# A change to a kernel

A Trainium2 kernel in Tile. Each change is traced through the code before it is run; then its result is given, and at the end why.

## The inputs

From the reference program:

~~~python
D_MODEL = 1024
BATCH = 1
SEQ = 1024
DEPTH = 1
EPS = 1e-6
POOL_WINDOWS = (2, 4, 8, 16)
N_POOL_GROUPS = len(POOL_WINDOWS)
POOL_WIDTH = D_MODEL // 2
POOL_GC = POOL_WIDTH // N_POOL_GROUPS
HEAD_DIM = 64
N_Q_HEADS = (D_MODEL // 2) // HEAD_DIM
N_KV_HEADS = 2
GROUP = N_Q_HEADS // N_KV_HEADS
ATTN_WIDTH = N_Q_HEADS * HEAD_DIM
KV_WIDTH = N_KV_HEADS * HEAD_DIM
WINDOW = 128
BLOCK = 128
NEG_INF = -1e30
ROPE_THETA = 500000.0
ROT_DIM = HEAD_DIM // 4
N_BRANCHES = 2
GATE_WIDTH = N_BRANCHES * D_MODEL
IN_SPLITS = (POOL_WIDTH, POOL_WIDTH + ATTN_WIDTH, POOL_WIDTH + ATTN_WIDTH + KV_WIDTH,
             POOL_WIDTH + ATTN_WIDTH + 2 * KV_WIDTH)
IN_WIDTH = POOL_WIDTH + ATTN_WIDTH + 2 * KV_WIDTH + GATE_WIDTH
D_FF = 4 * D_MODEL
kernel_name = "hybrid_pool_swa_sink_gated_block"
_drawn_inputs = setup_inputs
def setup_inputs(seed: int = 0) -> dict:
    key = jax.random.key(seed)
    ks = jax.random.split(key, 16)
    nrm = jax.random.normal
    f32 = jnp.float32
    def gain(k):
        return 1.0 + 0.1 * nrm(k, (DEPTH, D_MODEL), f32)
    return {
        "x": nrm(ks[0], (BATCH, SEQ, D_MODEL), f32),
        "g_mix_pre": gain(ks[1]),
        "w_in": nrm(ks[2], (DEPTH, D_MODEL, IN_WIDTH), f32) * D_MODEL ** -0.5,
        "b_in": 0.02 * nrm(ks[3], (DEPTH, IN_WIDTH), f32),
        "w_pool": nrm(ks[4], (DEPTH, N_POOL_GROUPS, POOL_GC, POOL_GC), f32) * POOL_GC ** -0.5,
        "pool_scale": 1.0 + 0.1 * nrm(ks[5], (DEPTH, POOL_WIDTH), f32),
        "attn_sinks": 0.5 * nrm(ks[6], (DEPTH, N_Q_HEADS), f32),
        "w_branch_pool": nrm(ks[7], (DEPTH, POOL_WIDTH, D_MODEL), f32) * POOL_WIDTH ** -0.5,
        "w_branch_attn": nrm(ks[8], (DEPTH, ATTN_WIDTH, D_MODEL), f32) * ATTN_WIDTH ** -0.5,
        "w_out": nrm(ks[9], (DEPTH, D_MODEL, D_MODEL), f32) * D_MODEL ** -0.5,
        "g_mix_post": gain(ks[10]),
        "g_mlp_pre": gain(ks[11]),
        "w_up": nrm(ks[12], (DEPTH, D_MODEL, D_FF), f32) * D_MODEL ** -0.5,
        "w_down": nrm(ks[13], (DEPTH, D_FF, D_MODEL), f32) * D_FF ** -0.5,
        "g_mlp_post": gain(ks[14]),
    }
def setup_inputs(seed=0):
    import zlib
    import numpy as np
    out = dict(_drawn_inputs(seed))
    spreads = {}
    factors = {'b_in': 3.3, 'attn_sinks': 8.0}
    for name, (base, spread) in spreads.items():
        noise = np.random.default_rng([zlib.crc32(name.encode()), seed]).standard_normal(out[name].shape)
        drawn = base * np.exp(spread * noise) if base else spread * noise
        out[name] = __import__('jax').numpy.asarray(drawn.astype(out[name].dtype))
    for name, factor in factors.items():
        out[name] = (out[name] * factor).astype(out[name].dtype)
    return out
~~~

## The kernel

This version passes the check below. Parts that the changes do not touch are left out, as marked.

~~~python
import numpy as np
from contextlib import ExitStack, nullcontext
import concourse.bass as bass
import concourse.tile as tile
from concourse import mybir
from concourse._compat import with_exitstack
F32 = mybir.dt.float32
F32R = mybir.dt.float32r
AF = mybir.ActivationFunctionType
ALU = mybir.AluOpType
AX = mybir.AxisListType
P = 128
S = 1024
# ... lines 14 to 24 left out
NF = F // P
# ... lines 26 to 40 left out
def block_kernel(ctx: ExitStack, tc, xt, x, consts, vecs, sinks, b_qkv, g_post, g_mlp, g_mlp_post,
# ... lines 42 to 53 left out
    def nm(s):
        cnt[0] += 1
        return f"{s}_{cnt[0]}"
    def stage(shape):
        return st.tile([P] + shape, F32, tag="st", name=nm("st"))
# ... lines 59 to 62 left out
    ga_ = ctx.enter_context(tc.tile_pool(name="ga", bufs=6))
    ap_pool = tc.tile_pool(name="ap", bufs=1)
    ap_ = ap_pool.__enter__()
    def at(tag, bufs, shape, dt=F32):
        return ap_.tile([P] + shape, dt, tag=tag, name=nm(tag), bufs=bufs)
    def bank(tag, shape=None):
        return psum["pool"].tile([P] + (shape or [512]), F32, tag=tag, name=nm(tag), bufs=psum["bufs"][tag])
    def small(n=8, tag="sm"):
        return sp.tile([P, n], F32, tag=tag, name=nm(tag))
    def flat(t):
        return t.rearrange("p a b -> p (a b)")
    def f32(ap):
        return ap.bitcast(F32)
    def split(hi, lo, src, eng=dve, first=None):
        if first is None:
            act.copy(hi, src)
        else:
            first.tensor_copy(hi, src)
        return eng.tensor_tensor(lo, src, f32(hi), ALU.subtract)
# ... lines 82 to 138 left out
    xpool = tc.tile_pool(name="xp", bufs=16, side="right", reuse_waits="tile")
# ... lines 140 to 169 left out
    for k in range(NK):
# ... lines 171 to 190 left out
        q = wslot([2, 512]) if k < 6 else ga_.tile([P, 2, 512], F32R, tag="ga", name=nm("wq"))
        if k % 2 == 0:
            wkv.append(ga_.tile([P, 2, 2, 256], F32R, tag="ga", name=nm("wkv")))
# ... lines 194 to 303 left out
    def score(n, g):
# ... lines 305 to 309 left out
        s4 = scores[n][:, :, 2 * g:2 * g + 2, :]
# ... lines 311 to 321 left out
    def score_prev(n, g):
        s4, other = prev.pop((n, g))
# ... lines 324 to 343 left out
    def attend_t(n):
        s8 = scores.pop(n)
        pt = [at("s4", 4, [NH, P], F32R) for _ in range(2)]
        bs = bank("sc", [2, 4, P])
# ... lines 348 to 403 left out
    class Pairs:
# ... lines 405 to 415 left out
        def operand(self, p, i):
            r0, r1_ = self.raw[2 * p], self.raw.get(2 * p + 1)
            if i in (5, 6, 3):
                if p not in self.sums:
                    self.sums[p] = ga_.tile([P, 2, 4, P], F32, tag="ga", name=nm("ws"))
                    dve.tensor_tensor(self.sums[p][:, 0], r1_[:, :4], r1_[:, 4:], ALU.add)
                src, s2 = self.sums[p][:, 0], self.sums[p][:, 1]
# ... lines 423 to 442 left out
            t = self.sums[p] = ga_.tile([P, 2, 4, P], F32, tag="ga", name=nm("ws"))
# ... lines 444 to 457 left out
        def mm(self, b, p, i, kts=range(4), after=False):
# ... lines 459 to 502 left out
        def rest(self, p, f1, b6, b7, b5, done=(), then=None, b4=None):
# ... lines 504 to 535 left out
        return ga_.tile([P] + shape, F32R, tag="ga", name=nm("ar"))
    def half(p, i):
        if i == 1:
            gt.f0[p] = ga_.tile([P, S], F32, tag="ga", name=nm("f0"))
# ... lines 540 to 562 left out
    def wb_mm(gi):
        whi, wlo = wb[gi]
        t = ga_.tile([P, D], F32, tag="ga", name=nm("wt"))
        bs = [bank("mm") for _ in range(2)]
# ... lines 567 to 579 left out
    def others():
# ... lines 581 to 601 left out
        steps = [(p, i) for p in spilled + (6, 7) for i in (1, 2)]
        for j, (p, i) in enumerate(steps[:16]):
# ... lines 604 to 607 left out
            if i == 1:
                gt.load(2 * steps[j + 4][0])
# ... lines 610 to 631 left out
    def chain_steps(gis):
        for gi in gis:
            f, step = chains[gi]
            w = WINDOWS[gi]
            if gi % 2 == 0:
                t = g32([S])
            elif 2 * step < w:
                t = ga_.tile([P, S], F32, tag="ga", name=nm("t"))
            elif gi == 1:
# ... lines 641 to 643 left out
            dve.tensor_tensor(t[:, step:], f[:, step:], f[:, :S - step], ALU.add)
            dve.tensor_copy(t[:, :step], f[:, :step])
            if step == 1:
                chain_u.append((gi, f))
            chains[gi] = t, 2 * step
# ... lines 649 to 655 left out
    def pool_diff(gi):
        w, (t, step) = WINDOWS[gi], chains.pop(gi)
        dve.scalar_tensor_tensor(t[:, :w - 1], t[:, :w - 1], 1.0 * w, cst[:, C_CNT:C_CNT + w - 1], ALU.mult, ALU.mult)
        nc.gpsimd.dma_start(t, u_dram[gi], accum_op=ALU.add)
        pool_raw[gi] = t
    def pool_split(gi, tile_):
        hi, lo = ysp[gi] = [flat(tile_([2, 512])) for _ in range(2)]
# ... lines 663 to 665 left out
    def gate_first(f, b):
        act.copy(f, b)
# ... lines 668 to 679 left out
    def gate_close_third(m, f, b):
        act.copy(f[:, :512], b)
        gate_close(m, f)
    def gate_result():
        return flat(yy.tile([P, 2, 512], F32, tag="y", name=nm("z")))
# ... lines 685 to 687 left out
    def load_x(kt, place):
        for k in (kt, 4 + kt):
            t = place()
            nc.sync.dma_start(t, xt[k])
            raw_x.setdefault(kt, []).append(t)
# ... lines 693 to 702 left out
    def split_gate(kt, place):
        for names, src in zip((("T1", "T3"), ("T4", "T2")), raw_x.pop(kt)):
            hi, lo = place(), place()
            split(flat(hi), flat(lo), src)
            for i, n in enumerate(names):
                gt.X[n][kt] = hi[:, i, :], lo[:, i, :]
    for kt in range(4):
        for n, (k, th) in (("B11", (kt, 0)), ("B21", (4 + kt, 0)), ("B22", (4 + kt, 1))):
            gt.X[n][kt] = xs_[k][th]
    LOW, HIGH = range(4), range(4, 8)
    with tc.manual_schedule(engines={mybir.EngineType.PE, mybir.EngineType.DVE, mybir.EngineType.Activation}):
# ... lines 714 to 737 left out
        wps = stage([4, P])
# ... lines 739 to 752 left out
        split(wpt[:, 0], wpt[:, 1], wps)
        wpts.append(wpt)
        fill(3.7)
        for n in range(NT):
# ... lines 757 to 796 left out
            fill({5: 2.0, 6: 2.6, 7: 0.0}.get(n, 0.6))
            if n + 3 < NT:
                post_qkv(n + 3)
            if n == 4:
                load_x(0, lambda: at("qkv", 3, [S]))
                gt.load(16, at("qkv", 3, [NK, P]))
# ... lines 803 to 819 left out
    psum["pool"] = ctx.enter_context(tc.tile_pool(name="ps", bufs=4, space=bass.MemoryType.PSUM,
                                                reuse_waits="tile"))
    psum["bufs"] = {"at": 4, "mm": 4}
    gp_pool = tc.tile_pool(name="gp", bufs=17, reuse_waits="tile")
    gp = gp_pool.__enter__()
    def g32(shape):
        return gp.tile([P] + shape, F32, tag="g", name=nm("g"))
    def gr(shape):
        return gp.tile([P] + shape, F32R, tag="g", name=nm("gr"))
    def g_place():
        return g32([S])
    def load_f0(p):
        f = gt.f0[p] = ga_.tile([P, S], F32, tag="ga", name=nm("f0")) if 1 <= p <= 7 else g32([S])
        nc.sync.dma_start(f, f_spill(p))
        if p not in (6, 7):
            nc.gpsimd.dma_start(f[:, :512], f_spill(p)[:, 512:], accum_op=ALU.add)
    def xp_tile(shape):
        return xp.tile([P] + shape, F32R, tag="x", name=nm("wx"))
    def load_pair_of(p):
        gt.load(2 * p)
        gt.load(2 * p + 1, xp.tile([P, NK, P], F32, tag="x", name=nm("r1")) if p < 6 and p % 2 == 0 else g32([NK, P]))
    with tc.manual_schedule(engines={mybir.EngineType.PE, mybir.EngineType.DVE, mybir.EngineType.Activation,
                                     mybir.EngineType.SP}):
        load_x(1, g_place)
        load_x(2, g_place)
        gt.m1(6, bank("mm"), ga_.tile([P, S], F32, tag="ga", name=nm("f0")))
        gt.split37(8, wslot)
        gt.split56(8, wslot)
        gt.m1(7, bank("mm"), ga_.tile([P, S], F32, tag="ga", name=nm("f0")))
# ... lines 849 to 859 left out
        held = g32([2, 512])
        b3 = {p: bank("at") for p in (8, 9)}
        gt.mm(b3[8], 8, 3)
        act.copy(held[:, 0, :], b3[8])
        gt.operand(9, 4)
        gt.mm(b3[9], 9, 3)
        act.copy(held[:, 1, :], b3[9])
        split_gate(1, lambda: gr([2, 512]))
        load_x(3, lambda: flat(yy.tile([P, 2, 512], F32, tag="y", name=nm("xr"))))
        scale_gate(2)
        act.activation(warm, r1[:, :1], AF.Sigmoid)
        late_banks = {(p, i): bank(t) for p, i, t in ((8, 6, "mm"), (8, 7, "mm"), (8, 5, "at"), (8, 4, "at"),
                                                      (9, 6, "mm"), (9, 7, "mm"), (9, 5, "at"), (9, 4, "at"))}
# ... lines 873 to 890 left out
    def early_sums(p):
        f1 = f1s[p] = gate_result()
        u2, v7 = gt.f0[p][:, 512:], f1[:, :512]
# ... lines 894 to 898 left out
        dve.tensor_tensor(f1[:, 512:], v7, b5, ALU.add)
# ... lines 900 to 909 left out
    def attn_hi(name, o, tile_):
        attn[name] = hi, _ = tile_([2, 512]), tile_([2, 512])
        act.copy(flat(hi), flat(attn_raw[o]))
    def attn_lo(name, o):
        hi, lo = attn[name]
        dve.tensor_tensor(flat(lo), flat(attn_raw[o]), flat(f32(hi)), ALU.subtract)
# ... lines 916 to 920 left out
    def attn_diff(o, other):
        t = attn_raw[o]
        act.activation(flat(t), flat(t), AF.Identity, scale=-1.0)
        nc.gpsimd.dma_start(t, attn_src(*other), accum_op=ALU.add)
    def attn_sum(dst, a, b):
        d, a, b = (flat(attn_raw[o]) for o in (dst, a, b))
# ... lines 927 to 933 left out
    MANUAL = {mybir.EngineType.PE, mybir.EngineType.DVE, mybir.EngineType.Activation,
              mybir.EngineType.Pool}
    V, U = slice(512, 1024), slice(0, 512)
    with tc.manual_schedule(engines=MANUAL):
# ... lines 938 to 942 left out
        gt.mm(gt.chain[0], 0, 6, after=True)
        act.copy(gt.f0[0][:, V], gt.chain[0])
        gt.split56(1, xp_tile)
        gt.m5(0, bank("at"))
# ... lines 947 to 949 left out
        gt.mm(gt.chain[0], 0, 7, after=True)
        gt.split37(1, wslot)
        for p in range(1, 7):
# ... lines 953 to 957 left out
            chain_steps(STEPS.get(p, ()))
# ... lines 959 to 961 left out
            f0, f1 = gt.f0.pop(p - 1), gate_result()
            act.copy(f1[:, V], b)
            dve.tensor_tensor(f1[:, V], f1[:, V], e, ALU.add)
# ... lines 965 to 969 left out
            act.copy(gt.f0[p][:, V], c)
# ... lines 971 to 976 left out
            act.copy(f1[:, U], b)
            dve.tensor_tensor(f1, f1, rb, ALU.mult)
# ... lines 979 to 984 left out
            gate_sigmoid(2 * p - 1, f1)
            dve.tensor_tensor(f0, f0, rb, ALU.mult)
            if p == 6:
                attn_hi("B11", (0, 0), yp_tile)
            gt.split37(p + 1, wslot)
            gate_sigmoid(2 * p - 2, f0)
            gt.m5(p, bank("at"))
# ... lines 992 to 996 left out
            if p == 6:
                attn_lo("B11", (0, 0))
                attn_diff((0, 0), (1, 0))
    def gate_load(m):
        t = g32([S])
# ... lines 1002 to 1005 left out
    def ba_load(p):
        t = ba_raw[p] = stage([NK, P])
        nc.sync.dma_start(t[:, :4], w_ba[2 * p])
        nc.sync.dma_start(t[:, 4:6], w_ba[2 * p + 1][:, 2:])
    def ba_sum(p):
        q = ba_sums[p] = stage([NK, P])
        nc.sync.dma_start(flat(q), s_dram[p])
# ... lines 1013 to 1015 left out
    def ba_put(p, items, hi, lo):
        for j, i in enumerate(items):
            ba_w[p, i] = tuple(t[:, 2 * j:2 * j + 2] for t in (hi, lo))
    def ba_split(p):
        for a, b, items in ((0, 4, (1, 2)), (4, 6, (4,))):
            t = wslot([2, b - a, P])
            split(flat(t[:, 0]), flat(t[:, 1]), flat(ba_raw[p][:, a:b]))
            ba_put(p, items, t[:, 0], t[:, 1])
    def ba_sums_hi(p):
        hi = wslot([NK, P])
        act.copy(flat(hi), flat(ba_sums[p]))
        ba_sums[p] = ba_sums[p], hi
    def ba_sums_lo(p):
        q, hi = ba_sums.pop(p)
        lo = wslot([NK, P])
        dve.tensor_tensor(flat(lo), flat(q), flat(f32(hi)), ALU.subtract)
        ba_put(p, (5, 6, 3, 7), hi, lo)
    def ba_mm(b, p, i, after=False):
        w, xo = ba_w.pop((p, i)), attn[OPERAND[i]]
        for kt in range(2):
            for j, (wh, xh) in enumerate(PASSES):
                pe.matmul(b, w[wh][:, kt, :], xo[xh][:, kt, :], start=not after and kt == 0 and j == 0,
                          stop=kt == 1 and j == 2, skip_group_check=after)
    def ba_m1(p):
        ba_first[p], ba_chain[p] = bank("at"), bank("mm")
        ba_mm(ba_first[p], p, 1)
        act.copy(ba_chain[p], ba_first[p])
    def ba_m2(p):
        b, z = ba_first.pop(p), ba_z[p][0]
        ba_mm(b, p, 2, after=True)
        dve.tensor_tensor(z[:, U], z[:, U], b, ALU.mult)
    def ba_m6(p):
        ba_f[p] = ga_.tile([P, S], F32, tag="ga", name=nm("fv"))
        ba_mm(ba_chain[p], p, 6, after=True)
        act.copy(ba_f[p][:, U], ba_chain[p])
    def ba_m5(p):
        ba_fifth[p] = bank("at")
        ba_mm(ba_fifth[p], p, 5)
    def ba_m7(p):
        f, z = ba_f[p][:, V], ba_z[p][1]
        ba_mm(ba_chain[p], p, 7, after=True)
        act.copy(f, ba_chain[p])
# ... lines 1058 to 1061 left out
        ba_mm(b, p, 4, after=True)
# ... lines 1063 to 1065 left out
        ba_mm(b, p, 3, after=True)
        dve.tensor_tensor(f, f, b, ALU.add)
        dve.tensor_tensor(z[:, V], z[:, V], f, ALU.mult)
    with tc.manual_schedule(engines=MANUAL):
        c, e, f0 = gt.chain.pop(6), gt.fifth.pop(6), gt.f0.pop(6)
        f1, g0, g1 = gate_result(), gt.f0.pop(7), g32([S])
        u2, b6 = g0[:, V], bank("at")
# ... lines 1073 to 1077 left out
        act.copy(f1[:, V], c)
        dve.tensor_tensor(f1[:, V], f1[:, V], e, ALU.add)
        gt.operand(7, 4)
        gt.mm(c, 6, 4, after=True)
        dve.tensor_tensor(u2, u2, b6, ALU.add)
        attn_block("B21", (0, 1), yp_tile)
        act.copy(f1[:, U], c)
        gt.mm(e, 6, 3, after=True)
        dve.tensor_tensor(f1, f1, rb, ALU.mult)
        ba_split(0)
        gate_sigmoid(13, f1)
        b7, b5 = bank("mm"), bank("at")
# ... lines 1090 to 1100 left out
        gt.mm(b7, 7, 4, after=True)
# ... lines 1102 to 1108 left out
        gt.mm(b5, 7, 3, after=True)
# ... lines 1110 to 1116 left out
        for p in range(4):
# ... lines 1118 to 1138 left out
            if p == 0:
                attn_block("T4", (0, 1), yp_tile)
                attn_block("B22", (1, 1), ar)
# ... lines 1142 to 1162 left out
    def split_half(tile_, src):
        t = tile_([2, 512])
        split(t[:, 0, :], t[:, 1, :], src)
        return t[:, 0, :], t[:, 1, :]
    def merged(m):
        zp = zm[m]
        first, second = zp[:, :512], zp[:, 512:]
        if m < 4:
            if m % 2 == 0:
                s3raw.append(ga_.tile([P, 2, 512], F32, tag="ga", name=nm("s3")))
            Am["A11"][m] = split_half(gr, first)
            dve.tensor_tensor(s3raw[m // 2][:, m % 2, :], first, second, ALU.subtract)
        else:
            k = m - 4
            s2, s1 = zm[k][:, :512], zm[k][:, 512:]
            Am["A12"][k] = split_half(ar, first)
            dve.tensor_tensor(s1, second, s1, ALU.subtract)
            dve.tensor_tensor(s2, s2, s1, ALU.add)
# ... lines 1181 to 1185 left out
    def wo_split(name, c, src, tile_):
        hi, lo = tile_(name + "h"), tile_(name + "l")
        split(hi, lo, flat(src))
# ... lines 1189 to 1191 left out
    def wo_raw(name, c, tile_):
        h, j = {"B11": (0, 0), "B12": (0, 1), "B21": (1, 0), "B22": (1, 1)}[name]
# ... lines 1194 to 1196 left out
    def wo_add(t, name, c):
        h, j = {"B11": (0, 0), "B12": (0, 1), "B21": (1, 0), "B22": (1, 1)}[name]
        nc.gpsimd.dma_start(t, wo_rows(c, h, j), accum_op=ALU.add)
# ... lines 1200 to 1205 left out
    def bp_load(m):
        wraw_of[m] = stage([4, P])
        nc.sync.dma_start(wraw_of[m], wbp_dram[m])
    def bp_split(m):
        t = wslot([2, 4, P])
        w_of[m] = t[:, 0], t[:, 1]
        split(*w_of[m], wraw_of.pop(m))
    def bp_mul(m):
# ... lines 1214 to 1218 left out
        zm.append(zp)
    b11 = {}
    with tc.manual_schedule(engines=MANUAL):
# ... lines 1222 to 1225 left out
        for m in range(8):
# ... lines 1227 to 1242 left out
            if m == 1:
                q1 = [wo_raw("B11", c, wraw) for c in range(2)]
                for c in range(2):
                    wo_add(q1[c], "B12", c)
            if m in (4, 5):
                b11[m - 4] = wo_raw("B11", m - 4, stage)
            if m in (5, 6):
                wo_split("B11", m - 5, b11[m - 5], wo_early)
    xpool.__exit__(None, None, None)
    xqpool = tc.tile_pool(name="xq", bufs=4, side="right", reuse_waits="tile")
    xq = xqpool.__enter__()
    opool = tc.tile_pool(name="wo", bufs=12, side="right", reuse_waits="tile")
# ... lines 1255 to 1259 left out
    b21 = [wo_raw("B21", c, stage) for c in range(2)]
# ... lines 1261 to 1273 left out
    def wo_mm(bs, a, w, after=False):
        for t in range(4):
            for k in range(4):
                for j, (ah, wh) in enumerate(PASSES):
                    pe.matmul(bs[t], Am[a][k][ah][:, t * P:(t + 1) * P], Wm[w][k][wh],
                              start=not after and k == 0 and j == 0, stop=k == 3 and j == 2, skip_group_check=after)
            yield t
    osq = sp.tile([P, 2, NT], F32, tag="osq", name="osq", bufs=1)
    nsq = sp.tile([P, NT], F32, tag="nsq", name="nsq", bufs=1)
    orr = sp.tile([P, NT], F32, tag="orr", name="orr", bufs=1)
    ort = sp.tile([P, 7, NT], F32, tag="ort", name="ort", bufs=1)
# ... lines 1285 to 1300 left out
    def load_res(n):
        xres[n] = g32([D])
# ... lines 1303 to 1309 left out
    raw = [None] * 4
    def tr_block(th, k):
        b = bank("at", [4, P])
        for i in range(4):
            pe.transpose(b[:, i, :], hs[4 * th + i][:, k * P:(k + 1) * P], ident)
        return flat(b)
    def build_first(kt, h):
        if h == 0:
            raw[kt] = g32([2, 512])
# ... lines 1319 to 1324 left out
        X["B21" if h else "B11"][kt] = t
    def tr_second(kt):
        return tr_block(1, kt), tr_block(1, 4 + kt)
    def build_second(kt, b12, b22):
        tmp = ga_.tile([P, 2, 512], F32, tag="ga", name=nm("tt"))
# ... lines 1330 to 1332 left out
        act.activation(t3, b12, AF.Identity, scale=g1)
        dve.scalar_tensor_tensor(r11, b12, g1, r11, ALU.mult, ALU.subtract)
        dve.scalar_tensor_tensor(t2, b22, g2, r11, ALU.mult, ALU.subtract)
        dve.scalar_tensor_tensor(t3, b22, g2, t3, ALU.mult, ALU.subtract)
        t = ar([2, 512])
        act.activation(t[:, 0, :], b22, AF.Identity, scale=g2)
        dve.scalar_tensor_tensor(t[:, 1, :], b22, g2, f32(t[:, 0, :]), ALU.mult, ALU.subtract)
        X["B22"][kt] = t
        both_splits("T3", "T2", kt, tmp)
        dve.tensor_tensor(r21, r21, t2, ALU.subtract)
    def both_splits(n1, n2, kt, src):
        hi, lo = (yy.tile([P, 2, 512], F32R, tag="y", name=nm(n1)) if kt == 0 else
                  fp.tile([P, 2, 512], F32R, tag="T", name=nm(n1)) for _ in range(2))
        split(flat(hi), flat(lo), flat(src))
        for i, n in enumerate((n1, n2)):
# ... lines 1348 to 1350 left out
    def up_close_first(f, b):
        act.activation(f, b, AF.Relu)
    f_odd = {}
    def up_close0(m, f):
        act.activation(f[:, 512:], f[:, 512:], AF.Relu)
        act.activation(f, f, AF.Square)
        def store():
            g = f_odd.pop(m + 1)
# ... lines 1359 to 1387 stand in the diff
    def up_close1(m, f):
        act.activation(f, f, AF.Relu)
        up_square(m, f)
    def up_square(m, f):
        act.activation(f, f, AF.Square)
        f_odd[m] = f
        nc.scalar.dma_start(f_dram[m // 2][:, 2:4, :], f.rearrange("p (a b) -> p a b", b=512))
    def up_close_third(m, f, b):
# ... lines 1396 to 1400 left out
    up = Pairs(w_up, up_big, lambda: g32([S]), up_close_first, up_close0, up_close1, up_close_third)
    X = up.X
    with tc.manual_schedule(engines=MANUAL):
        bp_mul(7)
        bm = [bank("mm") for _ in range(4)]
        merged(7)
        q3 = [wo_raw("B12", c, wraw) for c in range(2)]
        for c in range(2):
            wo_add(q3[c], "B22", c)
        for t in wo_mm(bm, "A11", "B11"):
            if t == 0:
                wo_split("B21", 0, b21[0], wo_tile)
            elif t == 1:
                wo_split("B21", 1, b21[1], wo_tile)
            else:
                wo_split("Q1", t - 2, q1[t - 2], wo_tile)
                wo_add(q1[t - 2], "B22", t - 2)
            ct[4 + t] = xq.tile([P, D], F32, tag="x1", name=nm("c2"))
            act.copy(ct[4 + t][:, :512], bm[t])
        flip(gpost_b[:, 512:], gpost_b[:, 512:])
        def s12(k):
            hi, lo = gr([D]), gr([D])
            split(hi, lo, zm[k])
            Am["S2"][k] = hi[:, :512], lo[:, :512]
            Am["S1"][k] = hi[:, 512:], lo[:, 512:]
        b22 = [wo_raw("B22", c, stage) for c in range(2)]
# ... lines 1427 to 1429 left out
        for t in wo_mm(bm, "A12", "B21", True):
            ct[t] = yy.tile([P, D], F32, tag="y", name=nm("c1"))
            act.copy(ct[t][:, :512], bm[t])
            sum4(t)
        for c in range(2):
            wo_split("B22", c, b22[c], wo_tile)
        ba = [bank("at") for _ in range(4)]
        for t in wo_mm(ba, "S1", "Q1"):
            act.copy(ct[4 + t][:, 512:], ba[t])
            Am["A22"][t] = split_half(ar, zm[4 + t][:, 512:])
            if t < 2:
                wo_split("Q2", t, q1[t], wo_tile)
                wo_add(q1[t], "B21", t)
# ... lines 1443 to 1448 left out
        bm = [bank("mm") for _ in range(4)]
        for t in wo_mm(bm, "S2", "Q2"):
            u = ct[4 + t]
            dve.tensor_tensor(u[:, :512], u[:, :512], bm[t], ALU.subtract)
            nc.gpsimd.dma_start(u[:, 512:], u[:, :512], accum_op=ALU.add)
# ... lines 1454 to 1458 left out
    CORE = {mybir.EngineType.PE, mybir.EngineType.DVE, mybir.EngineType.Activation}
    with tc.manual_schedule(engines={mybir.EngineType.PE}):
        for n in range(4):
            load_res(n)
        for t in wo_mm(ba, "S4", "B22", True):
# ... lines 1464 to 1479 left out
        bm = [bank("mm") for _ in range(4)]
# ... lines 1481 to 1511 left out
    fpool = tc.tile_pool(name="fp", bufs=12, side="right", reuse_waits="tile")
    fp = fpool.__enter__()
    NP = NF // 2
    NF0 = 7
    A_OF = {1: 0, 7: 1, 2: 2, 4: 3, 5: 4, 6: 5, 3: 6}
    B_OF = {"B11": (0, 0), "B12": (0, 1), "B21": (1, 0), "B22": (1, 1)}
    NS = NF // 4
    w_rows = w_dn.rearrange("(s k h) p n -> s h p k n", k=2, h=2)
    f_rows = f_dram.rearrange("(s k) p c n -> s c p k n", k=2)
    early_raw, opers = {}, {}
    def f_block(c, s_):
        return f_rows[s_, c]
    def w_block(name, s_):
        h, dj = B_OF[name]
        return w_rows[s_, h][:, :, dj * 512:(dj + 1) * 512]
    def m1_late(p):
        up.m1(p, bank("mm"), bcp.tile([P, S], F32, tag="bc", name=nm("f0")) if p < 6 else None)
# ... lines 1529 to 1531 left out
    with tc.manual_schedule(engines={mybir.EngineType.PE}):
# ... lines 1533 to 1583 left out
    def load_pair(p):
        up.load(2 * p)
        up.load(2 * p + 1, g32([NK, P]))
    load_pair(1)
    up.rest(0, ga_.tile([P, S], F32, tag="ga", name="f1_first"), b6, b7, bank("at"), done=(6, 7),
            b4=bank("mm"))
    for p in range(1, NP):
        first = p < NF0
        last = p == NP - 1
        for i in (6, 5, 7, 4, 3) if first else (1, 6, 2, 7, 5, 4, 3) if last else (1, 6, 2, 5, 7, 4, 3):
            up.operand(p, i)
        if p == NP - 1:
            for s_, (ft, wt) in ((0, (stage([2, 512]), stage([2, 512]))), (1, (stage([2, 512]), g32([2, 512]))),
                                 (2, (g32([2, 512]), g32([2, 512])))):
                nc.sync.dma_start(ft, f_block(A_OF[1], s_))
                nc.sync.dma_start(wt, w_block("B11", s_))
                early_raw[s_] = ft, wt
            fo = wslot([2, 512]), wslot([2, 512])
            split(*fo, early_raw[0][0])
            wo_ = gr([2, 512]), gr([2, 512])
            split(*wo_, early_raw[0][1])
            opers[1, 0] = fo, wo_
        if p < NP - 1:
            load_pair(p + 1)
        if last:
            up.m1(p, bank("at"))
        elif first:
            up.start(p, bank("mm"))
            up.m6(p)
        else:
            up.m1(p, bank("at"), chain=bank("mm"))
        if p > 1:
            up.m4(p - 1)
        if last:
            b6 = bank("at")
            up.mm(b6, p, 6)
        elif not first:
# ... lines 1621 to 1623 left out
        stores.pop(0)()
        if last:
            up.rest(p, g32([S]), b6, bank("mm"), bank("at"), done=(6,))
            stores.pop(0)()
            continue
        if not first:
            up.m2(p)
        up.m5(p, bank("at"))
        up.m7(p, g32([S]))
    flush()
    gfin_b = bcast(g_mlp_post, D)
    fpool.__exit__(None, None, None)
    gp_pool.__exit__(None, None, None)
    xqpool.__exit__(None, None, None)
    yp_pool.__exit__(None, None, None)
    rpool = tc.tile_pool(name="rp", bufs=24, side="right", reuse_waits="tile")
# ... lines 1640 to 1646 stand in the diff
        return raw_tile_of([2, 512])
    sq = sp.tile([P, 2, NT], F32, tag="fsq", name="fsq", bufs=1)
    rr = sp.tile([P, NT], F32, tag="frr", name="frr", bufs=1)
    junk = dl.tile([P, 512], F32, tag="junk", name="junk", bufs=1)
    res, xf = {}, {}
    def resident(name, s_):
        t = rp.tile([P, 2, 512], F32, tag="w", name=nm(name))
        nc.sync.dma_start(t, w_block(name, s_))
        res[name, s_] = t
    def streamed(name, s_):
# ... lines 1657 to 1663 stand in the diff
        else:
            ft = stage([2, 512]) if (i, s_) == (1, 3) else raw_tile()
            nc.sync.dma_start(ft, f_block(A_OF[i], s_))
            if i == 1:
# ... lines 1668 to 1691 stand in the diff
        else:
# ... lines 1693 to 1718 stand in the diff
        split(*w2, tt)
        w1, f1 = [ar([4, 256]) for _ in range(2)], [wslot([4, 256]) for _ in range(2)]
# ... lines 1721 to 1759 stand in the diff
            for j, (fh, wh) in enumerate(PASSES):
                pe.matmul(bs[t], fo[fh][:, k2, t * P:(t + 1) * P], wo_[wh][:, k2, :],
                          start=not after and s2 == 0 and k2 == 0 and j == 0,
                          stop=(s2, k2) == last[:2] and j == 2, skip_group_check=after)
    def fin_sq(n, dj, v):
        squared.append(act.activation(junk, v, AF.Square, scale=ROOT_D, accum_out=sq[:, dj, n:n + 1]))
    def fin_gain(dj, o, v):
        dve.tensor_tensor(o, v, gfin_b[:, dj * 512:(dj + 1) * 512], ALU.mult)
    def fin_half(n, dj, v):
        fin_sq(n, dj, v)
        fin_gain(dj, v, v)
    squared = []
    def read_x1(n, t):
        nc.sync.dma_start(flat(t), x1_dram[n])
        with tc.issue_after(squared[-1].ins):
            act.activation(flat(t), flat(t), AF.Identity, scale=ort[:, 4, n:n + 1])
        xf[n] = t
# ... lines 1777 to 1783 stand in the diff
        q = ort[:, 5, :]
        dve.reciprocal(ort[:, 4, :], r1)
        dve.tensor_tensor(q, r1, r1, ALU.mult)
        dve.scalar_tensor_tensor(q, q, EPS, nsq, ALU.mult, ALU.add)
        dve.scalar_tensor_tensor(ort[:, 6, :], q, EPS, q, ALU.mult, ALU.mult)
    def add_eps(ns, dj):
        dve.tensor_tensor(sq[:, dj, ns], sq[:, dj, ns], ort[:, 6, ns], ALU.add)
    def fin_out(n, hv):
        if n not in xf:
            read_x1(n, stage([2, 512]))
        for dj in (1, 0):
            o = xf[n][:, dj, :]
            dve.scalar_tensor_tensor(o, hv[dj][n % 4], rr[:, n:n + 1], o, ALU.mult, ALU.add)
            (nc.scalar if dj and n == NT - 1 else nc.sync).dma_start(out[n][:, dj * 512:(dj + 1) * 512], o)
    def last_tile(i, n, b, order):
        t = n - 4
        sums = small(2, "sq")
        b2 = bank("at", [256])
        for h, o in ((0, b[:, :256]), (1, b2)):
            c = slice(h * 256, (h + 1) * 256)
            for s2, k2, _ in order:
                fo, wo_ = opers[i, s2]
                for j, (fh, wh) in enumerate(PASSES):
                    pe.matmul(o, fo[fh][:, k2, t * P:(t + 1) * P], wo_[wh][:, k2, c],
                              start=h == 1 and k2 == 0 and j == 0, stop=k2 == 1 and j == 2, skip_group_check=h == 0)
# ... lines 1809 to 1815 left out
        s, ms, r, t2 = (small()[:, :1] for _ in range(4))
        act.activation(s, sums[:, 1:2], AF.Sqrt, bias=e)
        dve.scalar_tensor_tensor(c11[t], u[t], -0.5, gfin_b[:, :512], ALU.mult, ALU.mult)
        dve.tensor_tensor(ms, sums[:, 1:2], e, ALU.add)
        dve.reciprocal(r, s)
        dve.scalar_tensor_tensor(t2, r, r, ms, ALU.mult, ALU.mult)
        dve.scalar_tensor_tensor(t2, t2, 3.0, r, ALU.subtract, ALU.mult)
        xo = flat(xf[n])
        for q, a, b_, h in ((nc.scalar, 512, 1024, v[t]), (nc.sync, 0, 256, c11[t][:, :256]),
# ... lines 1825 to 1856 stand in the diff
            dve.scalar_tensor_tensor(v[t], v[t], -0.5, gfin_b[:, 512:], ALU.mult, ALU.mult)
            add_eps(slice(4, NT), 1)
            for n in range(4, NT):
# ... lines 1860 to 1924 stand in the diff
                dve.tensor_tensor(u[t], u[t], bs[t], ALU.add)
                fin_sq(n, 0, u[t])
                fin_gain(0, c11[t], u[t])
                rsqrt_sum(rr[:, n:n + 1], sq[:, 0, n:n + 1], sq[:, 1, n:n + 1])
# ... lines 1929 to 1934 stand in the diff
    f = np.float32
    c = np.ascontiguousarray
    w_in, b_in = a["w_in"][0], a["b_in"][0]
    q = w_in[:, 512:1024].reshape(D, NH, HD)[:, HEAD_ORDER, :].reshape(D, 512)
    bq = b_in[512:1024].reshape(NH, HD)[list(HEAD_ORDER)].reshape(512)
    def fm(w, nm_):
        kk = w.shape[0] // P
# ... lines 1942 to 1979 left out
def kernel(**inputs):
# ... lines 1981 to 1984 left out
    for name, arr in _layout(inputs):
        arrays[f"in_{name}_dram"] = np.ascontiguousarray(arr)
        args.append(nc.dram_tensor(f"in_{name}_dram", arr.shape, F32, kind="ExternalInput").ap())
    x1 = nc.dram_tensor("x1_dram", (NT, P, D), F32, kind="Internal").ap()
    spill = nc.dram_tensor("spill_dram", (28, P, S), F32, kind="Internal").ap()
# ... lines 1990 to 1992 left out
    with tile.TileContext(nc) as tc:
        block_kernel(tc, *args, x1, spill, wbp, fd, out)
    r = run_bass_kernel_spmd(nc, [arrays], core_ids=[0])
    return r.results[0]["out_0_dram"].reshape(1, S, D)
~~~

## The check

Each version is built for the chip and then run in the instruction-level simulator with its race detector on. The run must end, and the outputs must be finite and agree with the reference within bounds. A version can fail by a data race, a semaphore race, a deadlock, NaN or inf, wrong values, a read of memory that it has not written, or a refusal by the build. The simulator fills memory that was never written with NaN and refuses most reads of bytes that still belong to an earlier tile. Tile gives a tile its slot at its first write; tiles of one tag take their slots in the order in which the code first writes them, while other ready work may be reordered; a deadlock over slots is found when the kernel is built.

## Change 1, to the kernel above

~~~diff
--- before.py
+++ after.py
@@ -1359,29 +1359,31 @@
             t = g32([2, 512])
             s2 = t[:, 1, :]
             s4 = (g32([S]) if m < 2 * NF0 else bcp.tile([P, S], F32, tag="bc", name=nm("s4")))[:, :512]
-            dve.tensor_tensor(t[:, 0, :], f[:, 512:], g[:, 512:], ALU.add)
+            dve.tensor_tensor(t[:, 0, :], f[:, 512:], g[:, 512:], ALU.subtract)
             dve.tensor_tensor(t[:, 1, :], t[:, 0, :], f[:, :512], ALU.subtract)
             dve.tensor_tensor(f[:, 512:], f[:, :512], f[:, 512:], ALU.subtract)
-            dve.tensor_tensor(s4, g[:, :512], t[:, 1, :], ALU.subtract)
+            dve.tensor_tensor(s4, g[:, :512], t[:, 1, :], ALU.add)
             fd = f_dram[m // 2]
             q = nc.sync if m < NF - 2 else nc.scalar
             if m // 2 % 2 == 0:
-                dve.tensor_tensor(s2[:, 256:], s2[:, :256], s2[:, 256:], ALU.subtract)
-                s2_even.append(s2)
+                for s in (t[:, 0, :], s2):
+                    dve.tensor_tensor(s[:, 256:], s[:, :256], s[:, 256:], ALU.subtract)
+                s_even.append(t)
             else:
-                a = s2_even.pop()
-                e = g32([3, 256])
-                dve.tensor_tensor(e[:, 1, :], s2[:, 256:], a[:, 256:], ALU.subtract)
-                dve.tensor_tensor(e[:, 0, :], e[:, 1, :], a[:, :256], ALU.add)
-                dve.tensor_tensor(e[:, 2, :], s2[:, :256], e[:, 1, :], ALU.subtract)
-                q.dma_start(e_dram(m // 4), e)
+                t0 = s_even.pop()
+                for k, s in enumerate((t[:, 0, :], s2)):
+                    a, e = t0[:, k, :], g32([3, 256])
+                    dve.tensor_tensor(e[:, 1, :], s[:, 256:], a[:, 256:], ALU.subtract)
+                    dve.tensor_tensor(e[:, 0, :], e[:, 1, :], a[:, :256], ALU.add)
+                    dve.tensor_tensor(e[:, 2, :], s[:, :256], e[:, 1, :], ALU.subtract)
+                    q.dma_start(e_dram(5 + k, m // 4), e)
             q.dma_start(fd[:, 4:6, :], t)
             q.dma_start(fd[:, 0:2, :], f.rearrange("p (a b) -> p a b", b=512))
             q.dma_start(fd[:, 6, :], s4)
         stores.append(store)
-    stores, s2_even = [], []
-    def e_dram(s_):
-        return spill[s_][:, :768].rearrange("p (a b) -> p a b", b=256)
+    stores, s_even = [], []
+    def e_dram(i, s_):
+        return spill[NS * (i - 5) + s_][:, :768].rearrange("p (a b) -> p a b", b=256)
     def flush():
         while stores:
             stores.pop()()
@@ -1640,7 +1642,7 @@
     rp = rpool.__enter__()
     dl = ctx.enter_context(tc.tile_pool(name="dl", bufs=16, reuse_waits="tile"))
     def acc4(name):
-        return [dl.tile([P, 512], F32, tag="acc", name=nm(name), bufs=12) for _ in range(4)]
+        return [dl.tile([P, 512], F32, tag="acc", name=nm(name), bufs=8) for _ in range(4)]
     def raw_tile_of(shape):
         return dl.tile([P] + shape, F32, tag="raw", name=nm("raw"), bufs=4)
     def raw_tile():
@@ -1657,7 +1659,6 @@
         t = raw_tile()
         nc.sync.dma_start(t, w_block(name, s_))
         return t
-    behind = []
     def operands(i, s_):
         if i == 1 and s_ in early_raw:
             ft, wt = early_raw[s_]
@@ -1668,24 +1669,11 @@
                 resident("B11", s_)
                 if s_ - 3 in early_raw:
                     resident("B11", s_ - 3)
-                wt = res["B11", s_]
-            elif i == 5:
-                resident("B12", s_)
-                wt = res["B11", s_]
-                dve.tensor_tensor(wt, res["B12", s_], wt, ALU.subtract)
-            elif i == 2:
-                wt = streamed("B21", s_)
-            elif i == 3:
-                resident("B22", s_)
-                wt = res["B22", s_]
-            elif i == 6:
-                wt = res["B11", s_]
-            elif i == 7:
-                wt = res["B12", s_]
-            else:
-                wt = res["B21", s_]
-        if i == 6:
-            quarters(s_, ft, wt)
+            wt = (streamed("B21", s_) if i == 2 else streamed("B22", s_) if i == 3 else
+                  res["B12" if i == 7 else "B11", s_])
+        if i in HALVED:
+            quarters(i, s_, ft, wt)
+            nc.gpsimd.dma_start(wt, w_block("B22" if i == 5 else "B21", s_), accum_op=ALU.add)
             return
         if i == PRODUCTS[-1] and s_ >= NS - 2:
             fo, wo_ = ([rp.tile([P, 2, 512], F32R, tag="w", name=nm("hold")) for _ in range(2)] for _ in range(2))
@@ -1693,26 +1681,25 @@
             fo = wslot([2, 512]), wslot([2, 512])
             wo_ = ar([2, 512]), ar([2, 512])
         split(*fo, ft)
-        behind[:] = [split(*wo_, wt)]
+        split(*wo_, wt)
+        if i == 3:
+            w12 = res["B12", s_]
+            dve.tensor_tensor(w12, w12, wt, ALU.add)
         opers[i, s_] = fo, wo_
-    def differences(s_):
-        b11, b12, b22 = (res[n, s_] for n in ("B11", "B12", "B22"))
-        dve.tensor_tensor(b11, b22, b11, ALU.subtract)
-        w = halved(b11)
-        dve.tensor_tensor(b12, b22, b12, ALU.subtract)
+    def first_sum(s_):
+        w11 = res["B11", s_]
+        dve.tensor_tensor(w11, w11, res["B12", s_], ALU.add)
+    def quarter_sums(s_):
+        w = halved(res["B11", s_])
         tt = res["T", s_] = rp.tile([P, 4, 256], F32, tag="w", name=nm("T"))
         dve.tensor_tensor(tt[:, 0:2, :], w[:, 1::2, :], w[:, 0:2, :], ALU.subtract)
         dve.tensor_tensor(tt[:, 2, :], w[:, 3, :], tt[:, 0, :], ALU.subtract)
         dve.tensor_tensor(tt[:, 3, :], w[:, 2, :], tt[:, 2, :], ALU.subtract)
-    def last_weights(s_):
-        wt = res["B21", s_]
-        with tc.issue_after(behind[0].ins):
-            dve.tensor_tensor(wt, wt, res["B11", s_], ALU.subtract)
     def halved(t):
         return t.rearrange("p k (a b) -> p (k a) b", b=256)
-    def quarters(s_, ft, wt):
+    def quarters(i, s_, ft, wt):
         fs, w = raw_tile_of([3, 256]), halved(wt)
-        nc.sync.dma_start(fs, e_dram(s_))
+        nc.sync.dma_start(fs, e_dram(i, s_))
         tt = res.pop(("T", s_))
         f2, w2 = [wslot([3, 256]) for _ in range(2)], [ar([4, 256]) for _ in range(2)]
         split(*f2, fs)
@@ -1721,39 +1708,48 @@
         for k in (slice(2, 4), slice(0, 1)):
             split(w1[0][:, k, :], w1[1][:, k, :], w[:, k, :])
         split(*f1, halved(ft))
-        opers[6, s_] = f1, f2, w1, w2
+        opers[i, s_] = f1, f2, w1, w2
     PARTS = {1: (0, 0, 2, 0), 2: (0, 2, 2, 2), 3: (1, 2, 2, 3), 4: (0, 3, 3, 3), 5: (1, 0, 3, 0), 6: (1, 1, 3, 2),
              7: (0, 1, 3, 1)}
     ONTO = {2: (0, 0), 3: (0, 1), 4: (2, 0)}
     part = {}
     def block_of(t4, r, j):
         return t4[:, r:r + 2, j * 256:j * 256 + 256]
-    def quarters_mm(s_):
-        o = opers[6, s_]
-        order = (5, 6, 1, 7, 3, 2, 4) if s_ == 0 else (5, 6, 3, 1, 7, 2, 4)
+    def quarters_mm(i, s_):
+        o = opers[i, s_]
+        onto = ONTO if i == 6 else {}
+        order = (5, 6, 3, 1, 7, 2, 4)
         if s_ == 0:
-            for q in (5, 6, 1, 7, 3, 2, 4):
-                part[q] = bank("mm" if q in ONTO else "at", [2, 256])
-                if q in ONTO:
+            order = (5, 6, 1, 7, 3, 2, 4) if i == 5 else (5, 6, 1, 3, 7, 2, 4)
+            mine, other = ("at", "mm") if i == 5 else ("mm", "at")
+            for q in order:
+                part[q] = bank(other if q in ONTO else mine, [2, 256])
+                if q in onto:
                     act.copy(part[q], block_of(u4, *ONTO[q]))
         for q in order:
             fs, fk, ws, wk = PARTS[q]
             for t in range(2):
                 for j, (fh, wh) in enumerate(PASSES):
                     pe.matmul(part[q][:, t, :], o[fs][fh][:, fk, t * P:(t + 1) * P], o[ws][wh][:, wk, :],
-                              start=q not in ONTO and (s_, t, j) == (0, 0, 0), stop=(s_, t, j) == (NS - 1, 1, 2),
-                              skip_group_check=q in ONTO)
-    def quarters_close():
+                              start=q not in onto and (s_, t, j) == (0, 0, 0), stop=(s_, t, j) == (NS - 1, 1, 2),
+                              skip_group_check=q in onto)
+    def quarters_close(i):
         (a, c), (d, e) = ([h[:, k] for k in range(2)] for h in (stage([2, 2, 256]), stage([2, 2, 256])))
+        t4 = u4 if i == 6 else v4
+        w = block_of(t4, 2, 1)
         act.copy(a, part[1])
         dve.tensor_tensor(c, a, part[6], ALU.add)
         dve.tensor_tensor(e, c, part[5], ALU.add)
-        w = block_of(u4, 2, 1)
-        dve.tensor_tensor(w, w, part[5], ALU.add)
-        dve.tensor_tensor(d, c, part[7], ALU.add)
+        if i == 6:
+            dve.tensor_tensor(w, w, part[5], ALU.add)
+            dve.tensor_tensor(d, c, part[7], ALU.add)
+        else:
+            dve.tensor_tensor(d, c, part[7], ALU.add)
+            dve.tensor_tensor(w, d, part[5], ALU.add)
         for q, s in ((3, e), (2, a), (4, d)):
-            dve.tensor_tensor(block_of(u4, *ONTO[q]), s, part[q], ALU.add)
-        behind[:] = [dve.tensor_tensor(w, w, d, ALU.add)]
+            dve.tensor_tensor(block_of(t4, *ONTO[q]), s, part[q], ALU.add)
+        if i == 6:
+            dve.tensor_tensor(w, w, d, ALU.add)
     def down_mm(i, s_, bs, after, order, last=(NS - 1, 1)):
         for s2, k2, t in order:
             fo, wo_ = opers[i, s2]
@@ -1777,7 +1773,7 @@
     def load_x1(n):
         read_x1(n, rp.tile([P, 2, 512], F32, tag="w", name=nm("xf")))
     def square_x1(n):
-        t = flat(raw_tile())
+        t = flat(stage([2, 512]))
         nc.sync.dma_start(t, x1_dram[n])
         act.activation(t, t, AF.Square, scale=ROOT_D, accum_out=nsq[:, n:n + 1])
     def scaled_eps():
@@ -1825,32 +1821,25 @@
                             (nc.scalar, 256, 512, c11[t][:, 256:])):
             dve.scalar_tensor_tensor(xo[:, a:b_], h, t2, xo[:, a:b_], ALU.mult, ALU.add)
             q.dma_start(out[n][:, a:b_], xo[:, a:b_])
-    PRODUCTS = (1, 5, 2, 3, 6, 7, 4)
+    PRODUCTS = (1, 3, 5, 2, 6, 7, 4)
+    HALVED = (5, 6)
     LATE = 3
     LATE_ORDER = ([(5, 0), (5, 1), (6, 0), (7, 0)], [(6, 1), (7, 1)], [(5, 2), (6, 2), (7, 2)],
                   [(4, 3), (5, 3), (6, 3), (7, 3)])
     steps = [(i, s_) for i in PRODUCTS for s_ in range(NS)]
-    u4 = dl.tile([P, 4, 512], F32, tag="u4", name="u4", bufs=1)
-    u, v, c11, c12 = [u4[:, t, :] for t in range(4)], acc4("v"), acc4("c11"), acc4("c12")
-    banks = {}
+    u4, v4 = (dl.tile([P, 4, 512], F32, tag=n, name=n, bufs=1) for n in ("u4", "v4"))
+    u, v = ([t4[:, t, :] for t in range(4)] for t4 in (u4, v4))
+    c11, c12 = acc4("c11"), acc4("c12")
     AHEAD = 2
-    for j in range(1, AHEAD):
-        operands(*steps[j])
-    def given(i):
-        return tc.manual_schedule(engines={mybir.EngineType.DVE}) if i in (6, 7, 4) else nullcontext()
-    def ahead(j):
-        if j + AHEAD < len(steps):
-            with given(steps[j + AHEAD][0]):
-                operands(*steps[j + AHEAD])
     def after_sixth(t):
-        dve.tensor_tensor(c12[t], c12[t], u[t], ALU.add)
-        dve.tensor_tensor(v[t], v[t], u[t], ALU.add)
+        dve.tensor_tensor(c12[t], c12[t], u[t], ALU.subtract)
+        dve.tensor_tensor(v[t], v[t], u[t], ALU.subtract)
         fin_half(t, 1, c12[t])
         if t == 3:
             add_eps(slice(0, 4), 1)
             rsqrt_sum(rr[:, 0:4], sq[:, 0, 0:4], sq[:, 1, 0:4], 4)
     def after_seventh(t, b):
-        dve.tensor_tensor(v[t], v[t], b, ALU.add)
+        dve.tensor_tensor(v[t], v[t], b, ALU.subtract)
         dve.tensor_tensor(u[t], u[t], b, ALU.add)
         fin_sq(4 + t, 1, v[t])
         if t == 3:
@@ -1860,65 +1849,63 @@
                 load_x1(n)
         else:
             fin_gain(1, v[t], v[t])
-    for j, (i, s_) in enumerate(steps):
-        if (i, s_) == (3, NS - AHEAD):
-            for s2 in range(NS):
-                differences(s2)
-        if i == 6:
-            if s_ < NS - 1:
-                ahead(j)
-                quarters_mm(s_)
+    TAGS = {1: ("at",) * 4, 3: ("mm",) * 4, 2: ("mm", "at", "at", "at"), 7: ("at", "mm", "mm", "mm"),
+            4: ("mm", "at", "at", "at")}
+    banks = {}
+    def down_step(j, i, s_):
+        last = s_ == NS - 1
+        if i in HALVED and last:
+            with tc.manual_schedule(engines=CORE):
+                quarters_mm(i, s_)
+                quarters_close(i)
+        if j + AHEAD < len(steps):
+            operands(*steps[j + AHEAD])
+        if i in HALVED:
+            if not last:
+                quarters_mm(i, s_)
+            if i == 6 and 1 <= s_ < 5:
+                fin_half(s_ - 1, 0, c11[s_ - 1])
+            return
+        if s_ == 0:
+            banks[i] = [bank(tag) for tag in TAGS[i]]
+        bs = banks[i]
+        if i != 4 or s_ < NS - LATE:
+            down_mm(i, s_, bs, False, [(s_, k2, t) for k2 in range(2) for t in range(4)
+                                       if (i, s_, t) != (4, NS - LATE - 1, 3)])
+        if i == 1 and 1 <= s_ < 5:
+            for s2 in (2 * s_ - 2, 2 * s_ - 1):
+                resident("B12", s2)
+        if 4 <= j < 4 + NS:
+            first_sum(j - 4)
+        if i == 3:
+            quarter_sums(s_)
+            square_x1(s_)
+        if i == 2:
+            quarter_sums(s_)
+            if 1 <= s_ < 5:
+                dve.tensor_tensor(c12[s_ - 1], c12[s_ - 1], v[s_ - 1], ALU.add)
+        if i == 7:
+            if s_ < 4:
+                after_sixth(s_)
             else:
-                with tc.manual_schedule(engines=CORE):
-                    quarters_mm(s_)
-                    quarters_close()
-                with tc.issue_after(behind[0].ins):
-                    ahead(j)
-            continue
-        ahead(j)
-        if s_ == 0 and i in (1, 5, 7, 4):
-            tag = "mm" if i in (5, 4) else "at"
-            banks[i] = [bank(tag) for _ in range(4)]
-        bs = banks[{2: 1, 3: 5}.get(i, i)]
-        if i == 5:
-            square_x1(s_)
-        if i != 4 or s_ < NS - LATE:
-            down_mm(i, s_, bs, i in (2, 3), [(s_, k2, t) for k2 in range(2) for t in range(4)
-                                             if (i, s_, t) != (4, NS - LATE - 1, 3)])
-        if i == 7:
-            if s_ == 0:
-                for s2 in range(NS):
-                    resident("B21", s2)
-            with given(i):
-                if s_ < 4:
-                    after_sixth(s_)
-                else:
-                    last_weights(s_ - 4)
-                    fin_out(s_ - 4, (c11, c12))
-            continue
+                fin_out(s_ - 4, (c11, c12))
         if i == 4 and s_ < 4:
-            with given(i):
-                last_weights(s_ + 4)
-                after_seventh(s_, banks[7][s_])
-        if s_ < NS - 1:
-            continue
+            after_seventh(s_, banks[7][s_])
+        if not last:
+            return
         for t in range(4):
             if i == 1:
                 act.copy(u[t], bs[t])
-            elif i == 5:
-                act.copy(v[t], bs[t])
-            elif i == 2:
-                act.copy(c11[t], bs[t])
-                fin_half(t, 0, c11[t])
             elif i == 3:
                 act.copy(c12[t], bs[t])
-            else:
+            elif i == 2:
+                dve.tensor_tensor(c11[t], u[t], bs[t], ALU.add)
+            elif i == 4:
                 n = 4 + t
                 late = [(s2, k2, t2) for s2, t2 in LATE_ORDER[t] for k2 in range(2)]
                 if t == 3:
                     down_mm(i, s_, bs, False, late[:-2], late[-3])
-                    with tc.manual_schedule(engines={mybir.EngineType.PE, mybir.EngineType.DVE,
-                                                     mybir.EngineType.Activation}):
+                    with tc.manual_schedule(engines=CORE):
                         last_tile(i, n, bs[t], late[-2:])
                     continue
                 down_mm(i, s_, bs, False, late)
@@ -1929,6 +1916,11 @@
                 fin_out(n, (c11, v))
         if i == 2:
             scaled_eps()
+    with tc.manual_schedule(engines={mybir.EngineType.DVE}):
+        for j in range(1, AHEAD):
+            operands(*steps[j])
+        for j, step in enumerate(steps):
+            down_step(j, *step)
     rpool.__exit__(None, None, None)
 def _layout(inputs):
     a = {k: np.asarray(v) for k, v in inputs.items()}
~~~

### Trace

1. Hunks in order.
 - `store()`: signs of `t[:,0]` and `s4`; both halves of `t` get quarter sums; two `e` tiles (tag "g"); `e_dram(i, s_)` reaches spill rows 0..15.
 - `acc4`: 12 to 8 slots.
 - `operands`: new weight sources; `quarters` for 5 and 6; accumulating DMA onto `wt`.
 - `split` / `first_sum` / `quarter_sums` replace `differences` and `last_weights`.
 - `quarters_mm` / `quarters_close`: product 5 into `v4`, bank tags chosen per product.
 - `square_x1`: a stage tile.
 - Step loop: product order (1,3,5,2,6,7,4), `TAGS`, DVE in program order.

2. Algebra of the operands. `f` carries A11|A21 and `g` A12|A22, from slots 0..3 and `A_OF`. Now S1 = A21-A22, S2 = S1-A11, s4 = A12+S2, and slot 1 holds A11-A21. The weights are: 1 B11; 3 B22; 5 B11+B12; 2 B21; 6 B11+B12+B22; 7 B12+B22; 4 the sum of all four. This is Winograd's form with A's second column, B's second row and the second output column negated. It requires C11=p1+p2, C12=p3+p5-u, C22=p5-u-p7, C21=u+p7+p4, with u=p1+p6.

3. Do the closing lines give that? `c12 = p3` by `act.copy(c12[t], bs[t])`; `c12 += v` at (2,1..4); `c12 -= u` and `v -= u` in `after_sixth`; `v -= b`, `u += b` in `after_seventh`; `u += bs` for product 4. C11 is `u + bs` at (2,7), when u is still p1. All four agree.

4. Timing of the in-place weights, with NF=32 and NS=8. `operands` for step j+2 is traced at step j.
 - B11[0] is loaded in operands(1,3) at j=1; B12[0] at (1,1), j=1.
 - `first_sum(0)` runs at j=4. The last raw read of B11[7] is operands(1,7) at j=5; `first_sum(7)` is at j=11. For a middle s=4, the raw split is at j=2 and the sum at j=8. For s=0..2 product 1 uses `early_raw`, not the resident copy.
 - operands(3,s) at j=6+s makes B12+B22, after `first_sum(s)` at j=4+s read plain B12.
 - `quarter_sums(s)` at j=8+s reads B11+B12; operands(5,s) at j=14+s consumes T and then accumulates B22. The second `quarter_sums(s)` at j=24+s reads B11+B12+B22; operands(6,s) at j=30+s consumes it, then accumulates B21. operands(4,s) at j=46+s reads the total.
 Every read sees the wanted version.

5. Is the accumulating DMA legal and ordered? It is issued by `nc.gpsimd`, and the Trainium skill's DMA page ties accumulate to SWDGE and warns that other accesses to the same bytes must wait for its semaphore. Both accesses of `wt` are tile accesses, so dependencies are drawn on either side; `quarters` reads `w` first and `quarter_sums` writes only T. Destination and `w_block` are both [128,2,512] F32. Closed.

6. Quarter data. Slots 4 and 5 are products 5 and 6 by `A_OF[5]=4`, `A_OF[6]=5`; `e_dram(5+k, m//4)` pairs k=0 with slot 4 and k=1 with slot 5. Rows are 0..7 and 8..15 of 28, 768 of 1024 columns. `s_even` holds the even pair's `t`, popped by the next odd pair; its DMAs only read. Rows 8..15 may have had other users earlier; those definitions are left out, but `spill` is a tracked tensor.

7. `quarters_close(5)`: c=p1+p6, e=c+p5, d=c+p7, w=d+p5. Block (2,1) is thus p1+p6+p7+p5, the value product 6 adds to its old w. The three other blocks of `v4` are written as `s + part`. Nothing in `v4` is read before this writes all four blocks.

8. PSUM bits. Product 5 has `onto = {}`, so each part's first matmul has start: it clears the bank and sets 256 columns; t=1 overwrites the other half and sets it. Product 6 seeds parts 3, 2, 4 from `u4` and accumulates without start. The Trainium skill's PSUM page says engine writes do not set the bits, and that a matmul adds only where they are set. The parts with seeds take "at" banks, whose last users are product 2 (all 512 columns) or a part of product 5 (both halves). Bits are set, so the seed is kept.

9. Bank counts per tag, four each.
 - "at": 1 takes 4; 5 takes 4; 2 takes 3; 6 takes 3; 7 takes 1; 4 takes 3.
 - "mm": 3 takes 4; 5 takes 3; 2 takes 1; 6 takes 4; 7 takes 3; 4 takes 1.
 At j=16 the "at" banks were freed by product 1's copies and "mm" by product 3's. At j=24, product 2 needs three "at": `quarters_close(5)` at j=23 stands before. At j=32, product 6 needs product 2's banks, released by `c11 = u + bs` at j=31. At j=48 one "mm" left by 6 plus three "at" suffice. `b2` takes the "at" bank that `after_seventh(0, ...)` freed.

10. Could fixed DVE order lock on slots? `ga` has 6; a plain product takes two `ar` per step, three steps make 6. A halved product takes four: (5,0) and (5,1) already want 8. The low-half splits of operands(5,1) then wait for PE's earlier steps, and those of (5,2) for (5,0). The matmuls of (5,0) need only earlier DVE work and banks freed by ACT. At the last halved step the new order puts `quarters_mm` and `quarters_close` before `operands(*steps[j + AHEAD])`, so the close is not behind a blocked split. At j=22, operands(2,0) needs 2 beside the 4 of (5,7): 6 in all. No cycle appears.

11. Pool "w" of 24: B11 8, B12 8, T 8, exactly 24 at j=15. The 25th tile, T at j=24, takes a slot released at j=14. The eight `hold` tiles and `xf` come after second T's and B12 are released. Tag "raw" of 4: two tiles per step, `square_x1` has moved away. Tag "acc": c11 and c12 are 8 tiles; `v4` takes 8 KiB where 4×2 KiB went, so space is unchanged.

12. Tag "g", 17 slots: one further `e` per odd pair. At the last store: five early tiles (three raw, two `wo_`), f, g, two `t` and two `e` make eleven; s4 comes from `bc`. Mid-loop pressure grows by one short-lived tile whose last reader is a DMA; left-out users prevent an exact count.

13. Statistics: `nsq` is complete at (3,7), `scaled_eps` at (2,7), `add_eps` at (7,3). `fin_half(n,0,...)` at (6,1..4) precedes `rsqrt_sum` at (7,3). The removed `issue_after(behind...)` only shaped order; DVE program order now covers it. `CORE` nested inside the DVE schedule is new here, and its treatment is not visible.

14. No fault was met. The riskiest new access is the in-place chain on `res["B11", s_]` with accumulating DMAs, closed by `quarter_sums(s_)` at j=24+s against the accumulate at j=14+s. What remains are slot pressure in left-out lines and the nested schedule. The forecast is a pass.

Verdict before the run: it passes the check (chance of passing: 77 in 100).

### Result

The version deadlocked.

~~~text
DeadlockException: Deadlock detected!
Tile at_1380_8703 (needed by I-8704, InstTensorCopy from kernel.py::1728) is waiting for a slot of tag 'at' of pool 'ps' (bufs=4); all of that tag's slots are held by at_1304_8329, at_1305_8330, at_1306_8331, at_1378_8700.
Tile ar_1360_8627 (needed by I-8631, InstTensorCopy from kernel.py::78) is waiting for a slot of tag 'ga' of pool 'ga' (bufs=6); all of that tag's slots are held by ar_1347_8570, ar_1348_8571, ar_1349_8576, ar_1350_8577, ar_1358_8621, ar_1359_8622.
Tile mm_1379_8702 (needed by I-8731, InstMatmult from kernel.py::1733) is waiting for a slot of tag 'mm' of pool 'ps' (bufs=4); all of that tag's slots are held by mm_1303_8328, mm_1375_8697, mm_1376_8698, mm_1377_8699.
Tile raw_1383_8751 (needed by I-8752, InstDMACopy from kernel.py::1702) is waiting for a slot of tag 'raw' of pool 'dl' (bufs=4); all of that tag's slots are held by raw_1354_8615, raw_1365_8674, raw_1366_8676, raw_1382_8749.
If the tiles on a line above must be live at the same time, raise bufs= for their tag or give some of them another tag.
  line 1985, in kernel: with tile.TileContext(nc) as tc:
~~~

## Trying a fix

Three lines of the message form one cycle. Line 1728 is the seed copy of `quarters_mm(6, 0)`: `at_1380` waits for `at_1304` to `at_1306`, product 2's banks, and `mm_1379` (line 1733) for its `mm_1303`. Only `dve.tensor_tensor(c11[t], u[t], bs[t], ALU.add)` at (2,7) frees them. With DVE in program order, that add stands behind `operands(6,1)`, traced first at j=31. There `ar_1360` needs a seventh `ga` slot: (6,0) holds `ar_1347` to `ar_1350`, (6,1) holds `ar_1358` and `ar_1359`. Those of (6,0) each need the matmuls of a part that still lacks its bank. Step 10 covered only product 5, whose banks ACT frees. The add replaced an ACT copy. A repair must free the banks without DVE; restoring that copy does so and keeps product order and tags. The waiting raw tile follows.

~~~diff
--- before.py
+++ after.py
@@ -1900,5 +1900,6 @@
                 act.copy(c12[t], bs[t])
             elif i == 2:
-                dve.tensor_tensor(c11[t], u[t], bs[t], ALU.add)
+                act.copy(c11[t], bs[t])
+                dve.tensor_tensor(c11[t], c11[t], u[t], ALU.add)
             elif i == 4:
                 n = 4 + t
~~~

ACT is outside the outer fixed order, so the copies run once product 2 ends, free its four banks and let (6,0) finish; its `ga` slots then release the split of (6,1). The later add still reads `u` as p1, before `quarters_close(6)` on DVE, and precedes `fin_half`. No tile is added. Products 7 and 4 find their banks closed or free beforehand. The risk is a second slot cycle or a wrong value later, in code the build had not reached. Chance of passing: 76 in 100.

The patched version passed the check.

The pass confirms that emptying product 2's banks on ACT opens the ring, and that no second fault stood behind it in this check; the patched version was not run on a chip. The patch cures the fault and leaves the product order and the DVE order as they were. It gives up the direct add from PSUM: each of the four tiles now takes an ACT copy and a DVE add. The sentence that a repair must free the banks without DVE is too strict. Tracing the matmuls and the DVE add of (2,7) before `operands(6,1)`, as the change already does for `quarters_close` at the last halved step, would also take the release out from behind the blocked split.

## Why change 1 failed

The deciding rule comes from the code and the message: under the outer `manual_schedule`, a DVE instruction that must wait also holds back each DVE instruction traced after it, bank releases included. The wait for a slot need not be DVE's own: line 78 is the ACT copy in `split`, and the DVE subtract of that split waits for this copy. Before the change, `act.copy(c11[t], bs[t])` stood outside such an order. The build stops while the instructions are being ordered, so no program exists and nothing reaches a chip.

The trace in hindsight. Step 10 failed. It tested slot locking at product 5, where "banks freed by ACT" holds for `act.copy(u[t], bs[t])` and `act.copy(c12[t], bs[t])`, then wrote "No cycle appears" without repeating the test at product 6.

Step 9 had already named the missing edge: product 2's banks are "released by `c11 = u + bs` at j=31". It took tracing at j=31 as enough and did not set that DVE add against the operands call traced earlier in the same `down_step`.

Step 10's "6 in all" at j=22 also drops the four tiles of (5, 6), whose `quarters_mm` is traced after that call. The wait there is harmless, since those matmuls need only earlier work. Step 14's "No fault was met" falls with step 10.

To carry over. When a change puts an engine into program order, or moves the release of a slot onto such an engine, check whether an instruction traced before that release on the same engine waits, itself or through another engine, for a slot that only work needing the release can free. Here the release is product 2's banks, the earlier instruction belongs to the prefetch of (6,1), and the work is the matmuls of (6,0).
